# A change to a kernel

A Trainium2 kernel in raw Bass. Each change is traced through the code before it is run; then its result is given, and at the end why.

## The inputs

From the reference program:

~~~python
D_MODEL = 1024
BATCH = 1
SEQ = 1024
DEPTH = 2
DEC_BATCH = 8
DEC_SEQ = 4
PAST_LEN = 2048
PAGE_SIZE = 128
N_A = DEPTH // 2
N_B = DEPTH - N_A
POOL_WINDOWS = (2, 4, 8, 16)
N_POOL_GROUPS = len(POOL_WINDOWS)
W_A = 2 * D_MODEL
GW = W_A // N_POOL_GROUPS
POOL_BUF = max(POOL_WINDOWS) - 1
HEAD_DIM = 64
N_HEADS = D_MODEL // HEAD_DIM
W_B = N_HEADS * HEAD_DIM
Q_BLOCK = 128
EPS = 1e-6
NEG = -1e30
F_BIAS_CENTER = 3.0
kernel_name = 'yoco_pool_forgetting_attention_step'
_drawn_inputs = setup_inputs
def setup_inputs(seed: int = 0) -> dict:
    key = jax.random.key(seed)
    ks = jax.random.split(key, 24)
    f32 = jnp.float32
    n_pages = PAST_LEN // PAGE_SIZE
    n_used = DEC_BATCH * n_pages
    n_phys = n_used + n_used // 4
    nrm = lambda k, s, sc: jax.random.normal(k, s, f32) * sc
    page_table = jax.random.permutation(ks[0], n_phys)[:n_used].reshape(DEC_BATCH, n_pages).astype(jnp.int32)
    kv_w = jnp.concatenate([
        nrm(ks[1], (D_MODEL, 2 * W_B), D_MODEL ** -0.5),
        nrm(ks[2], (D_MODEL, N_HEADS), 0.1 * D_MODEL ** -0.5)], axis=1)
    return {
        'x_prompt': nrm(ks[3], (BATCH, SEQ, D_MODEL), 1.0),
        'x_sample': nrm(ks[4], (DEC_BATCH, DEC_SEQ, D_MODEL), 1.0),
        'state_pool': nrm(ks[5], (N_A, DEC_BATCH, POOL_BUF, W_A), 1.0),
        'cache_k': nrm(ks[6], (n_phys, PAGE_SIZE, N_HEADS, HEAD_DIM), 1.0),
        'cache_v': nrm(ks[7], (n_phys, PAGE_SIZE, N_HEADS, HEAD_DIM), 1.0),
        'cache_logf': jax.nn.log_sigmoid(F_BIAS_CENTER + nrm(ks[8], (n_phys, PAGE_SIZE, N_HEADS), 0.5)),
        'page_table': page_table,
        'c_prompt': nrm(ks[9], (BATCH, D_MODEL), 1.0),
        'c_sample': nrm(ks[10], (DEC_BATCH, D_MODEL), 1.0),
        'ada_w': nrm(ks[11], (DEPTH, D_MODEL, 3 * D_MODEL), 0.5 * D_MODEL ** -0.5),
        'ada_b': nrm(ks[12], (DEPTH, 3 * D_MODEL), 0.02),
        'pre_g': 1.0 + nrm(ks[13], (DEPTH, D_MODEL), 0.05),
        'post_g': 1.0 + nrm(ks[14], (DEPTH, D_MODEL), 0.05),
        'a_in_w': nrm(ks[15], (N_A, D_MODEL, 2 * W_A), D_MODEL ** -0.5),
        'a_grp_w': nrm(ks[16], (N_A, N_POOL_GROUPS, GW, GW), GW ** -0.5),
        'a_scale': 1.0 + nrm(ks[17], (N_A, W_A), 0.1),
        'a_out_w': nrm(ks[18], (N_A, W_A, D_MODEL), W_A ** -0.5),
        'kv_g': 1.0 + nrm(ks[19], (D_MODEL,), 0.05),
        'kv_w': kv_w,
        'f_b': F_BIAS_CENTER + nrm(ks[20], (N_HEADS,), 0.5),
        'b_in_w': nrm(ks[21], (N_B, D_MODEL, 2 * W_B), D_MODEL ** -0.5),
        'b_out_w': nrm(ks[22], (N_B, W_B, D_MODEL), W_B ** -0.5),
    }
def setup_inputs(seed=0):
    import zlib
    import numpy as np
    out = dict(_drawn_inputs(seed))
    spreads = {}
    factors = {'cache_logf': 3.233, 'post_g': 2.787}
    for name, (base, spread) in spreads.items():
        noise = np.random.default_rng([zlib.crc32(name.encode()), seed]).standard_normal(out[name].shape)
        drawn = base * np.exp(spread * noise) if base else spread * noise
        out[name] = __import__('jax').numpy.asarray(drawn.astype(out[name].dtype))
    for name, factor in factors.items():
        out[name] = (out[name] * factor).astype(out[name].dtype)
    return out
~~~

## The kernel

This version passes the check below. Parts that the changes do not touch are left out, as marked.

~~~python
from contextlib import ExitStack
import concourse.bass as bass
from concourse import mybir
ALU = mybir.AluOpType
ACT = mybir.ActivationFunctionType
AX_X = mybir.AxisListType.X
F32 = mybir.dt.float32
F32R = mybir.dt.float32r
I32 = mybir.dt.int32
P = 128
D = 1024
KD = D // P
SEQ = 1024
# ... lines 14 to 17 left out
T = SEQ + NS
TT = QB + 1
NCH = 3
CH = T // NCH
W_A = 2 * D
KA = W_A // P
WINDOWS = (2, 4, 8, 16)
NG = len(WINDOWS)
GT = KA // NG
HIST = max(WINDOWS) - 1
SEG = HIST + NT
UW = HIST + SEQ + NB * SEG
NCOND = 1 + NB
NH = 16
HD = 64
NP = NH // 2
PAGE = 128
NPG = 16
PAST = NPG * PAGE
NR = NH * NT
EPS = 1e-6
NEG = -1e30
# ... lines 40 to 45 stand in the diff
QUAD = 32
TOKEN_GROUPS = ((0, 1, 2), (3, 4, 5), (6, 7, 8))
def rows_of(i):
    return P if i < QB else NS
def stream_weight(sp, w, j, src):
    if j >= RAW:
# ... lines 52 to 66 stand in the diff
    hi, lo = w["hi"], w["lo"]
# ... lines 68 to 76 stand in the diff
    return acc[:, :, 0:CH]
def as_thirds(ap):
    return ap.rearrange("p (c t) -> p c t", c=NCH)
def build(nc, x_prompt, x_sample, state_pool, cache_k, cache_v, cache_logf, page_table, c_prompt,
          c_sample, ada_w, ada_b, pre_g, post_g, a_in_w, a_grp_w, a_scale, a_out_w, kv_g, kv_w,
          f_b, b_in_w, b_out_w, y_prompt, y_sample, pool_prompt, pool_sample, k_prompt, v_prompt,
          logf_prompt, k_sample, v_sample, logf_sample):
    ctx = ExitStack()
    n_phys = cache_k.shape[0]
    base = (nc.sbuf_base + 31) // 32 * 32
    top = nc.sbuf_usable_end // 32 * 32
    size = {F32: 4, F32R: 4, I32: 4}
    class Arena:
        def __init__(self, at):
            self.at = at
        def take(self, name, shape, dt=F32):
            n = size[dt]
            for d in shape[1:]:
                n *= d
            t = nc.alloc_sbuf_tensor_at(name, shape, dt, offset=self.at)
            self.at = (self.at + n + 31) // 32 * 32
            assert self.at <= top, (name, self.at - top)
            return t
    stage_sems = []
    def sem(name):
        stage_sems.append(nc.alloc_semaphore(name))
        return stage_sems[-1]
    s_pout = [nc.alloc_semaphore(f"s_pout{i}") for i in range(2)]
    s_tout = [nc.alloc_semaphore(f"s_tout{i}") for i in range(2)]
    s_lout = nc.alloc_semaphore("s_lout")
    s_xout = [nc.alloc_semaphore(f"s_xout{i}") for i in range(2)]
    def end_stage():
        nc.clear_and_free_semaphores(list(stage_sems))
        stage_sems.clear()
        nc.all_engine_barrier()
    def scratch(name, shape):
# ... lines 113 to 118 stand in the diff
    zT_d = scratch("zT_d", (NP, P, T))
    og_d = scratch("og_d", (NP, P, T))
    negF_d = scratch("negF_d", (NH, SEQ))
    G_d = scratch("G_d", (NB * NH, PAST + NS))
    x_p = x_prompt.rearrange("a (t p) d -> p (a t) d", p=P)
    x_s = x_sample.rearrange("b t d -> (b t) d")
    yp = y_prompt.rearrange("a (t p) d -> p (a t) d", p=P)
    ys = y_sample.rearrange("b t d -> (b t) d")
    kp = k_prompt.rearrange("a (t p) h d -> p (a t) (h d)", p=P)
    vp = v_prompt.rearrange("a (t p) h d -> p (a t) (h d)", p=P)
    ks = k_sample.rearrange("b t h d -> (b t) (h d)")
    vs = v_sample.rearrange("b t h d -> (b t) (h d)")
    lfp = logf_prompt.rearrange("a (t p) h -> p (a t) h", p=P)
    lfs = logf_sample.rearrange("b t h -> (b t) h")
    def w_tiles(mat, k0, kt, n0, n):
        return mat[k0 * P:(k0 + kt) * P, n0:n0 + n].rearrange("(k p) n -> p k n", p=P)
    keep = Arena(base)
    ident = keep.take("ident", [P, P])
    modA = keep.take("modA", [P, 2, KD, NCOND])
    modB = keep.take("modB", [P, 2, KD, NCOND])
    chan = keep.take("chan", [P, 3 * KD + KA])
# ... lines 140 to 145 left out
    actH = keep.take("actH", [P, KA, T], F32R)
    actL_at = keep.at
    actL = keep.take("actL", [P, KA, T], F32R)
# ... lines 149 to 151 left out
    upper = Arena(LF_at)
    LF = upper.take("LF", [P, NPG, NB * NH])
    early = Arena(act_at)
    qT = early.take("qT", [P, 2, SEQ])
    kT = early.take("kT", [P, 2, SEQ])
    Vt = early.take("Vt", [P, 2, QB, P])
    B_at = early.at
    B = early.take("B", [P, 2, PAST + NS])
    between_at = early.at
    early = Arena(actL_at)
    nF = early.take("nF", [P, 2, 2, SEQ])
    K_at = early.at
    K = early.take("K", [P, KR, D])
    q_s = early.take("q_s", [P, NP, NS])
    k_s = early.take("k_s", [P, NP, NS])
    early_at = early.at
    K_ahead = Arena(V_at).take("K_ahead", [P, VR, D])
    ps = ctx.enter_context(nc.psum_tensor("ps", [P, 8, BANK], F32))
    acc = [ps[:, 0:3, :], ps[:, 3:6, :]]
    def weight_ring(tag, arena):
# ... lines 172 to 178 stand in the diff
            "used": sem(f"w_used_{tag}"),
        }
    def chainer(name):
        s, n = sem(name), [0]
        def link(eng, ins):
            n[0] += 1
            ins.then_inc(s, 1)
            eng.wait_ge(s, n[0])
        return link
    def b_t(ap):
        return ap[:, :, 1:NCOND].unsqueeze(3).broadcast_to([P, KD, NB, NT])
    class NormedTranspose:
        BANKS = (6, 7, 2, 5)
        TMP = 4
        def bank(self, n):
            return self.BANKS[n % len(self.BANKS)]
        def __init__(self, tag, targets, tmp):
            self.targets, self.tmp = targets, tmp
            self.done = sem(f"done_{tag}")
            self.turned = sem(f"turned_{tag}")
            self.high = sem(f"high_{tag}")
            self.low = [sem(f"low{i}_{tag}") for i in range(2)]
            self.full = sem(f"full_{tag}")
            self.rounds = [(g, k) for g in range(QB // 4) for k in range(KD)]
        def parts(self, lo, hi):
            nt = len(self.targets)
            for n in range(lo, hi):
                g, k = self.rounds[n]
                for i, (k0, A, B) in enumerate(self.targets):
                    yield n * nt + i, k0, A, B, g, k, n
        def pe(self, pe, x_tok, x_ready, x_count, lo=0, hi=None):
            nt, hi = len(self.targets), len(self.rounds) if hi is None else hi
            for n in range(lo, hi):
# ... lines 212 to 220 left out
            if hi < n:
# ... lines 222 to 228 left out
        def act(self, act, lo=0, hi=None):
            for m, k0, A, B, g, k, n in self.parts(lo, len(self.rounds) if hi is None else hi):
                act.wait_ge(self.full, m + 1)
                act.copy(actH[:, k0 + k, g * BANK:(g + 1) * BANK], self.tmp[:, m % self.TMP, :]).then_inc(self.high, 1)
        def low_part(self, eng, m, k0, g, k):
            cols = slice(g * BANK, (g + 1) * BANK)
            eng.wait_ge(self.high, m + 1)
            eng.tensor_tensor(actL[:, k0 + k, cols], self.tmp[:, m % self.TMP, :],
                              actH[:, k0 + k, cols].bitcast(F32), ALU.subtract).then_inc(self.low[m % 2], 1)
        def pool(self, pool, lo=0, hi=None):
            for m, k0, A, B, g, k, n in self.parts(lo, len(self.rounds) if hi is None else hi):
                if m % 2:
                    self.low_part(pool, m, k0, g, k)
        def dve(self, dve, link, lo=0, hi=None):
            tmp, hi = self.tmp, len(self.rounds) if hi is None else hi
            every = [(k0, g, k) for _, k0, _, _, g, k, _ in self.parts(0, len(self.rounds))]
            for m, k0, A, B, g, k, n in self.parts(lo, hi):
                dve.wait_ge(self.turned, n + 1)
                src, t = ps[:, self.bank(n), :], tmp[:, m % self.TMP, :]
                if m >= self.TMP:
                    dve.wait_ge(self.low[m % 2], (m - self.TMP) // 2 + 1)
# ... lines 250 to 256 left out
            if hi < len(self.rounds):
                return
            m = len(every)
            dve.wait_ge(self.low[0], m // 2)
            dve.wait_ge(self.low[1], m // 2)
# ... lines 262 to 265 left out
            for k0, A, B in self.targets:
                hi, lo = (x[:, k0:k0 + KD, SEQ:T] for x in (actH, actL))
# ... lines 268 to 282 left out
                link(dve, dve.tensor_copy(hi, t3))
                dve.tensor_tensor(lo, t3, hi.bitcast(F32), ALU.subtract).then_inc(self.done, 1)
# ... lines 285 to 307 left out
    class GroupTranspose:
        def __init__(self, tag, targets, tmp):
            self.targets, self.tmp = targets, tmp
            self.turned, self.high, self.full = sem(f"turned_{tag}"), sem(f"high_{tag}"), sem(f"full_{tag}")
            self.low = [sem(f"low{i}_{tag}") for i in range(2)]
# ... lines 313 to 320 left out
        def lows(self, pe, m):
            for e in range(2):
                n = max([c for x, c in self.lower[:m] if x == e], default=0)
                if n:
                    pe.wait_ge(self.low[e], n)
        def parts(self, g):
            for k in range(KD):
                for i, (k0, A, B) in enumerate(self.targets):
                    m = (g * KD + k) * len(self.targets) + i
                    yield m, k0 + k, A, B, k, ps[:, self.bank(g, k), 0:len(TOKEN_GROUPS[g]) * P], g * KD + k + 1
        def last_parts(self, lo, hi):
            for q in range(lo, hi):
                i, k = q // KD, q % KD
                k0, A, B = self.targets[i]
                yield self.base + q, k0 + k, A, B, k, self.place(q), self.last * KD + i + q // 2 + 1
# ... lines 336 to 350 left out
        def pe_last(self, pe, lo, hi, x_tok, x_ready):
            pe.wait_ge(x_ready, 3 * len(TOKEN_GROUPS))
            for q in range(lo, hi):
# ... lines 354 to 367 left out
        def act(self, act, parts):
            for m, slot, A, B, k, src, turn in parts:
                c = self.cols(m)
                act.wait_ge(self.full, m + 1)
                act.copy(actH[:, slot, c], self.tmp[:, m % 4, 0:c.stop - c.start]).then_inc(self.high, 1)
        def low_part(self, eng, m, slot):
            c = self.cols(m)
            eng.wait_ge(self.high, m + 1)
            eng.tensor_tensor(actL[:, slot, c], self.tmp[:, m % 4, 0:c.stop - c.start],
                              actH[:, slot, c].bitcast(F32), ALU.subtract).then_inc(self.low[self.lower[m][0]], 1)
        def pool(self, pool, parts):
            for m, slot, A, B, k, src, turn in parts:
                if self.lower[m][0] == 1:
                    self.low_part(pool, m, slot)
        def dve(self, dve, parts):
            late = []
            for m, slot, A, B, k, src, turn in parts:
                c = self.cols(m)
                dve.wait_ge(self.turned, turn)
                if m >= 4:
                    e, count = self.lower[m - 4]
                    dve.wait_ge(self.low[e], count)
# ... lines 390 to 395 left out
                if self.lower[m][0] == 0:
                    late.append((m, slot))
                if len(late) > 1:
                    self.low_part(dve, *late.pop(0))
            for m, slot in late:
                self.low_part(dve, m, slot)
        def dve_sample(self, dve, i, link):
            k0, A, B = self.targets[i]
            for e, count in self.lower[self.base + (i + 1) * KD - 2:self.base + (i + 1) * KD]:
                dve.wait_ge(self.low[e], count)
# ... lines 406 to 410 left out
            hi, lo = (x[:, k0:k0 + KD, SEQ:T] for x in (actH, actL))
# ... lines 412 to 423 left out
            link(dve, dve.tensor_copy(hi, t3))
            dve.tensor_tensor(lo, t3, hi.bitcast(F32), ALU.subtract).then_inc(self.sampled, 1)
    def stage_front():
# ... lines 427 to 440 left out
        vrow = a.take("vrow", [3 * KD + KA, P])
# ... lines 442 to 455 left out
        histT = Arena(actL_at + (KD + GT + 2) * SLOT).take("histT", [P, KA, NB * HIST])
# ... lines 457 to 494 left out
        link_in, plink_in = chainer("dve_chain1"), chainer("pool_chain1")
        normed_in = NormedTranspose("l0", [(0, modA[:, 0], modB[:, 0])], tmp_in)
        HALF = len(normed_in.rounds) // 2
        U_s = [U[:, i, HIST + SEQ:UW].rearrange("p (b s) -> p b s", s=SEG) for i in range(2)]
        W_s = [win[:, i, HIST + SEQ:UW].rearrange("p (b s) -> p b s", s=SEG) for i in range(2)]
        X3 = (range(0, 3), range(3, 6), range(6, 9))
        tag, nk, layer = "t0", 2 * KD, 0
        targets = [(0, kvg, None), (KD, modA[:, 1], modB[:, 1])]
        a = Arena(rows_at)
        mov = Arena(a.at).take(f"mov_{tag}", [P, 4, T])
        first_mov = Arena(act_at + (KD + GT) * SLOT).take(f"mov0_{tag}", [P, 4, T])
        y = a.take(f"y_{tag}", [P, 3, D])
        x_in = a.take(f"x_in_{tag}", [P, 3, D])
        G = a.take(f"G_{tag}", [P, 2, D])
        postg_at = a.at
        postg = a.take(f"postg_{tag}", [P, D])
        junk = Arena(postg_at).take(f"junk_{tag}", [P, D])
        tmp = a.take(f"tmp_{tag}", [P, 4, 3 * P])
        ss = a.take(f"ss_{tag}", [P, 2, TT])
        rstd = a.take(f"rstd_{tag}", [P, 2, TT])
# ... lines 515 to 520 stand in the diff
        s_x = [sem(f"s_x{i}_{tag}") for i in range(3)]
        s_y, s_ya, s_yd = (sem(f"{n}_{tag}") for n in ("s_y", "s_ya", "s_yd"))
        s_ss, s_ss2, s_var, s_std = (sem(f"{n}_{tag}") for n in ("s_ss", "s_ss2", "s_var", "s_std"))
        s_scaled, s_new, s_xn, s_out = sem(f"s_scaled_{tag}"), sem(f"s_new_{tag}"), sem(f"s_xn_{tag}"), s_xout[0]
        link = chainer(f"dve_chain_{tag}")
# ... lines 526 to 531 stand in the diff
        fx = a.take("fx", [NH, T])
        fe = a.take("fe", [NH, T])
        lfT = a.take("lfT", [NH, T])
        F = a.take("F", [NH, SEQ])
        fb = a.take("fb", [NH, 1])
        lrow = a.take("lrow", [P, TT, NH])
        b = Arena(early_at)
        X = b.take("X", [NS, NB, NH])
        bm = b.take("bm", [NS, NB, NH])
        tsel = b.take("tsel", [NS, NT])
        one = b.take("one", [P, 1])
        G2 = b.take("G2", [P, NS])
        assert b.at <= actL_at + KD * T * 4
        LT = B[:, 0, 0:PAST + NT]
        kinds = [("k", p) for p in range(NP)] + [(x, p) for x in "vqz" for p in range(NP)]
        kinds.insert(2, ("f", 0))
        W = NH * HD
        col = {"k": (kv_w, 0), "v": (kv_w, W), "f": (kv_w, 2 * W), "q": (b_in_w[0], 0), "z": (b_in_w[0], W)}
        jobs += [w_tiles(col[x][0], 0, KD, col[x][1] + p * P, NH if x == "f" else P) for x, p in kinds]
        outputs = [x for x in kinds if x[0] != "f"]
# ... lines 552 to 555 left out
        LAST_KV = 2 * NP
        ROWS, LF_TURN, NEWF = LAST_KV + 2, LAST_KV + 6, LAST_KV + 9
# ... lines 558 to 579 left out
        def finished(eng, g, i):
            if i < 2:
                eng.wait_ge(s_y, 2 * g + i + 1)
            else:
                eng.wait_ge(w["used"], N_IN + nk * (g + 1))
# ... lines 585 to 590 left out
        def rest(dve, k):
            dve.wait_ge(s_high, k + 1)
            dve.tensor_tensor(actL[:, k, :], first_mov[:, k] if k < 4 else mov[:, k % 4],
                              actH[:, k, :].bitcast(F32), ALU.subtract).then_inc(s_low, 1)
        def early_high(act):
            act.wait_ge(w["used"], N_IN - 2)
            for k in range(4):
                cast(act, k)
        def early_low(dve, i):
            dve.wait_ge(w["used"], N_IN - 2)
            for k in (2 * i, 2 * i + 1):
                rest(dve, k)
        with nc.Block() as block:
            @block.sync
            def _(sp):
                def condition(r):
# ... lines 607 to 615 left out
                    buf, landed = ada[r % 3], s_ad[r % 3]
                    if k == KD:
                        for q, (l, c) in enumerate(COLS[n]):
                            sp.dma_start(buf[q * QUAD:q * QUAD + NCOND, 0:BANK],
                                         ada_b[l:l + 1, c:c + BANK].broadcast_to([NCOND, BANK])).then_inc(landed, 16)
                    elif n == 1:
                        for l in range(2):
                            sp.dma_start(buf[:, l * D:(l + 1) * D], ada_w[l][k * P:(k + 1) * P, 2 * D:3 * D]).then_inc(landed, 16)
                    else:
                        l = COLS[n][0][0]
                        sp.dma_start(buf[:, :], ada_w[l][k * P:(k + 1) * P, 0:2 * D]).then_inc(landed, 16)
# ... lines 627 to 634 left out
                    condition(r)
                for n in range(RAW):
                    stream_weight(sp, w, n, jobs_in[n])
                for r in range(6, KD + 1):
                    condition(r)
                sp.dma_start(x_tok[:, 6:QB, :], x_p[:, 6:QB, :]).then_inc(s_xin[2], 16)
                sp.dma_start(x_tok[0:NS, QB, :], x_s).then_inc(s_xin[2], 16)
                sp.dma_start(hist[:, :], state_pool[0].rearrange("b r c -> (b r) c")).then_inc(s_hist, 16)
                for n, src in enumerate(jobs_in):
                    if n >= RAW:
                        stream_weight(sp, w, n, src)
                    if n + 4 in PIECE:
                        condition(PIECE[n + 4])
                    if n in BIAS_LOAD:
                        condition(BIAS_LOAD[n])
                sp.wait_ge(s_ak, 3 * KD)
                for k in range(4):
                    sp.wait_ge(s_gout[k % 2], 16 * (k // 2 + 1))
                    sp.dma_start(first_mov[:, k], g_d[k]).then_inc(s_lead[k], 16)
                for g, tiles in enumerate(TOKEN_GROUPS):
# ... lines 655 to 660 stand in the diff
                                sp.wait_ge(s_pk, KA)
                            else:
                                sp.wait_ge(s_low, k + 1)
                            sp.wait_ge(s_gout[k % 2], 16 * ((k + 4) // 2 + 1))
                            sp.dma_start(mov[:, k % 4], g_d[k + 4]).then_inc(s_in[k % 4], 16)
                        if g == 0 and k == 8:
                            for i in range(2):
                                sp.wait_ge(s_gout[i], 16 * KA // 2)
                            sp.wait_ge(s_gates, 64)
                            sp.dma_start(G[:, 0, :], gate_d[layer, 0:1, :].broadcast_to([P, D])).then_inc(s_g, 16)
                            sp.dma_start(postg[:, :], post_g[layer:layer + 1, :].broadcast_to([P, D])).then_inc(s_g, 16)
                            for b in range(NB):
                                sp.dma_start(G[b * NT:(b + 1) * NT, 1, :],
                                             gate_d[layer, 1 + b:2 + b, :].broadcast_to([NT, D])).then_inc(s_gs, 16)
                        if k == nk - (1 if g == 0 else 2):
                            if g == 0:
                                sp.wait_ge(s_low, nk)
                            else:
# ... lines 679 to 684 stand in the diff
                def page(t):
                    sp.reg_load(reg, pt[0:1, t:t + 1])
                    return bass.ds(sp.snap(reg, min_val=0, max_val=n_phys - 1), 1)
                def stored(x):
                    return s_oout[order[x] % 2], 16 * (outs_before[x] + 1)
                def first_loads(j):
                    if j == 26:
                        sp.wait_ge(w["used"], N0 + LAST_KV + 1)
                        for t in range(KR):
                            sp.dma_start(K[:, t], cache_k[page(t)].rearrange("a k h d -> (a k) (h d)")).then_inc(s_first, 16)
                    elif j == 27:
                        sp.wait_ge(*stored(("k", 0)))
                        sp.wait_ge(*stored(("q", 0)))
                        sp.dma_start(qT[:, 0], qT_d[0, :, 0:SEQ]).then_inc(s_first, 16)
                        sp.dma_start(kT[:, 0], kT_d[0, :, 0:SEQ]).then_inc(s_first, 16)
                    elif j == 28:
                        sp.wait_ge(s_lout, 48)
                        for h in range(2):
                            sp.dma_start(nF[:, 0, h], negF_d[h:h + 1, :].broadcast_to([P, SEQ])).then_inc(s_first, 16)
                        sp.wait_ge(s_tout[turn[("v", 0)] % 2], 32 * (turn[("v", 0)] // 2 + 1))
# ... lines 705 to 728 left out
                for j in range(len(kinds)):
                    stream_weight(sp, w, N0 + j, jobs[N0 + j])
# ... lines 731 to 733 left out
                            sp.dma_start(fb[:, :], f_b.rearrange("(h a) -> h a", a=1)).then_inc(s_fb, 16)
                    for t in range(8 * (j - 3), min(8 * (j - 2), NB * NPG)) if j >= 3 else ():
                        sp.dma_start(LF[:, t % NPG, t // NPG * NH:(t // NPG + 1) * NH],
                                     cache_logf[page(t)].rearrange("a k h -> (a k) h")).then_inc(s_lfc, 16)
                    first_loads(j)
                sp.wait_ge(s_first, 16 * FIRST)
            @block.gpsimd
            def _(pool):
                pool.memset(ident[:, :], 0.0).then_inc(s_id, 1)
                pool.wait_ge(s_id, 1)
                pool.affine_select(out=ident[:, :], in_=ident[:, :], compare_op=ALU.not_equal, fill=1.0,
                                   base=0, pattern=[[-1, P]], channel_multiplier=1).then_inc(s_const, 1)
                pool.memset(scT[:, :, :], 0.0).then_inc(s_const, 1)
                for t in range(HIST):
                    pool.memset(inv[:, t:t + 1], 1.0 / (t + 1)).then_inc(s_inv, 1)
                split_range(pool, w, jobs_in, 0, 2)
                normed_in.pool(pool)
                pool.wait_ge(normed_in.turned, len(normed_in.rounds) + 1)
                for i in range(2):
# ... lines 753 to 761 stand in the diff
                plink(pool, pool.memset(v, 1.0))
                plink(pool, pool.affine_select(out=v, in_=v, compare_op=ALU.is_ge, fill=0.0, base=0,
# ... lines 764 to 770 stand in the diff
                    n, k = items[r]
                    pe.wait_ge(s_ad[r % 3], landings[r])
                    for q in range(4):
                        mm = pe.matmul(ps[q * QUAD:(q + 1) * QUAD, 4 if n == 0 else 6, :], scT[:, k, :],
                                       ada[r % 3][:, q * BANK:(q + 1) * BANK], start=k == 0, stop=k == KD - 1)
                    mm.then_inc(s_ak, 1)
                def turn_condition(n):
                    pe.wait_ge(s_mrow, n + 1)
                    r = n * (KD + 1) + KD
                    for i in range(BANK // P):
                        mm = pe.transpose(ps[:, 5 if n == 0 else 6, i * P:(i + 1) * P], ada[r % 3][:, i * P:(i + 1) * P],
                                          ident[:, :])
                    mm.then_inc(s_mT, 1)
                def turn_history(m):
                    if m >= 2:
                        pe.wait_ge(s_hc, m - 1)
                    for i in range(4):
                        j = 4 * m + i
                        mm = pe.transpose(ps[:, 6 + m % 2, i * NB * HIST:(i + 1) * NB * HIST], hist[:, j * P:(j + 1) * P],
                                          ident[0:NB * HIST, 0:NB * HIST])
# ... lines 791 to 807 left out
                pe.transpose(ps[:, 5, BANK // 2:BANK // 2 + 3 * KD + KA], vrow[:, :],
                             ident[0:3 * KD + KA, 0:3 * KD + KA]).then_inc(s_vT, 1)
# ... lines 810 to 813 left out
                def step(n, c, k):
                    for p, (wt, act) in enumerate((("hi", actH), ("hi", actL), ("lo", actH))):
                        mm = pe.matmul(acc[n][:, c, 0:CH], w[wt][:, n, k, :], act[:, k, c * CH:(c + 1) * CH],
# ... lines 817 to 823 left out
                for m in range(2 * HALF):
                    c, k = m // HALF, m % HALF
                    pe.wait_ge(normed_in.low[m % 2], m // 2 + 1)
                    for n in range(2):
                        if m == 0:
                            pe.wait_ge(w["split"], n + 1)
# ... lines 830 to 834 left out
                for n in range(2):
# ... lines 836 to 839 left out
                    mm.then_inc(w["used"], 1)
                late = 1
                for n, (kind, gr, i) in enumerate(kinds_in):
# ... lines 843 to 845 left out
                    was, gw, iw = kinds_in[n - 2]
                    pe.wait_ge({"u": s_U, "z": s_sz, "m": s_gated}[was], gw * GT + iw + 1)
                    if kind == "m":
                        pe.wait_ge(s_pl, (gr + 1) * GT)
                        product(pe, w, n, GT, acc[n % 2], actH, actL, PH)
                    else:
                        product(pe, w, n, KD, acc[n % 2], actH, actL, 0)
                    if n == 2:
                        pe.wait_ge(s_hc, 4)
                        finish_tile(0)
                    if late is not None:
                        finish_tile(late)
                    late = j if kind == "u" else None
                    if n in PIECE:
                        if PIECE[n] == 2 * (KD + 1):
                            pe.wait_ge(s_mrow, 2)
                        condition(PIECE[n])
                    if n == 43:
                        turn_condition(2)
                for g, tiles in enumerate(TOKEN_GROUPS):
# ... lines 866 to 874 stand in the diff
                                pe.wait_ge(s_gated, KA if n else KA - 1)
                            if k == 0 and n == 3:
                                pe.wait_ge(s_pkfree, 2 * KA)
                            if k == 0 and n >= 4:
                                pe.wait_ge(s_ya, n - 3)
                                pe.wait_ge(s_yd, n - 3)
                                if i == 0 and g >= 2:
                                    pe.wait_ge(normed.full, len(targets) * KD * (g - 1))
                            for s, (act, wt) in enumerate(((actH, hi), (actH, lo), (actL, hi))):
                                for c in range(2):
                                    mm = pe.matmul(ps[0:rows_of(t), 2 * (n % 4) + c, :], act[:, k, at],
                                                   wt[:, c * BANK:(c + 1) * BANK],
                                                   start=k == 0 and s == 0, stop=k == nk - 1 and s == 2)
                            if i < 2 and k == nk - 1:
                                mm.then_inc(s_y, 1)
                        mm.then_inc(w["used"], 1)
                        if g and 5 <= k < 5 + KD:
                            normed.pe(pe, g - 1, k - 5, x_in, s_xn)
                def turn_forget(i):
                    pe.wait_ge(s_lfc, 16 * NB * NPG)
                    if i >= 2:
                        pe.wait_ge(s_LT, i - 1)
                    else:
                        pe.wait_ge(s_lrow, 1)
                    for g in range(4):
                        mm = pe.transpose(ps[:, 6 + i % 2, g * P:(g + 1) * P], LF[:, 4 * i + g, :], ident[:, :])
# ... lines 901 to 907 stand in the diff
                                mm = pe.matmul(acc[n][:, c, 0:CH], wt[:, k, :], act[:, k, c * CH:(c + 1) * CH],
                                               start=k == 0 and p == 0, stop=k == KD - 1 and p == 2)
                    return mm
                pe.wait_ge(s_ya, TT)
                pe.wait_ge(s_yd, TT)
                normed.lows(pe, normed.base)
                for n in range(2):
                    first_chunks(n, (0, 1))
                normed.pe_last(pe, 0, KD, x_in, s_xn)
                normed.pe_sample(pe, 0, x_in)
                normed.lows(pe, normed.base + KD)
                pe.wait_ge(normed.sampled, 1)
                for n in range(2):
                    first_chunks(n, (2,)).then_inc(w["used"], 1)
                    normed.pe_last(pe, KD + 4 * n, KD + 4 * n + 4, x_in, s_xn)
                normed.pe_sample(pe, 1, x_in)
                pe.wait_ge(normed.sampled, 2)
                late = kinds[0]
                for n, x in enumerate(kinds):
                    if n == 1:
# ... lines 928 to 938 left out
                    if n == LAST_KV + 1:
                        normed.lows(pe, len(normed.lower))
                    product(pe, w, N0 + n, KD, acc[n % 2], actH, actL, 0 if x[0] in "kvf" else KD)
# ... lines 942 to 965 left out
            def _(act):
# ... lines 967 to 1008 left out
                for n, (kind, gr, i) in enumerate(kinds_in):
                    j = gr * GT + i
                    A = acc[n % 2]
# ... lines 1012 to 1014 left out
                    act.wait_ge(w["used"], n + 1)
                    if kind == "u":
# ... lines 1017 to 1020 left out
                        act.copy(U[:, j % 2, HIST:HIST + 2 * CH].rearrange("p (c t) -> p c t", c=2),
                                 A[:, 0:2, 0:CH])
                        act.copy(U[:, j % 2, HIST + 2 * CH:HIST + SEQ], A[:, 2, 0:SEQ - 2 * CH])
                        act.copy(U_s[j % 2][:, :, HIST:SEG],
                                 A[:, 2, SEQ - 2 * CH:CH].rearrange("p (b t) -> p b t", b=NB)).then_inc(s_U, 1)
# ... lines 1026 to 1045 left out
                for k in range(4, nk):
                    if k == KD:
                        act.wait_ge(w["used"], N_IN)
# ... lines 1049 to 1085 left out
                for n, x in enumerate(kinds):
# ... lines 1087 to 1095 left out
                    act.wait_ge(w["used"], N0 + n + 1)
# ... lines 1097 to 1100 left out
                    dst, src = as_thirds(o[:, m % 2]), thirds(acc[n % 2])
# ... lines 1102 to 1124 left out
            def _(dve):
# ... lines 1126 to 1161 left out
                link_in(dve, dve.tensor_copy(chan[:, :], ps[:, 5, BANK // 2:BANK // 2 + 3 * KD + KA]))
# ... lines 1163 to 1176 left out
                for n, (kind, gr, i) in enumerate(kinds_in):
                    j = gr * GT + i
                    u = U[:, j % 2]
                    if kind == "u":
# ... lines 1181 to 1188 left out
                        while step < size_w:
                            lo = 2 * step - 1
                            link_in(dve, dve.tensor_tensor(win[:, at, lo:UW], src[:, lo:UW], src[:, lo - step:UW - step], ALU.add))
# ... lines 1192 to 1195 left out
                        link_in(dve, dve.scalar_tensor_tensor(
                            out=pooled[:, 0:SEQ], in0=src[:, HIST:HIST + SEQ], scalar=1.0 / size_w,
                            in1=u[:, HIST:HIST + SEQ], op0=ALU.mult, op1=ALU.subtract))
                        cut = size_w - 1
                        link_in(dve, dve.tensor_tensor(pooled[:, 0:cut], src[:, HIST:HIST + cut], inv[:, 0:cut], ALU.mult))
                        link_in(dve, dve.tensor_tensor(pooled[:, 0:cut], pooled[:, 0:cut], u[:, HIST:HIST + cut], ALU.subtract))
                        dve.scalar_tensor_tensor(
                            out=pooled[:, SEQ:T].rearrange("p (b t) -> p b t", b=NB), in0=ws[:, :, HIST:SEG],
                            scalar=1.0 / size_w, in1=U_s[j % 2][:, :, HIST:SEG], op0=ALU.mult,
                            op1=ALU.subtract).then_inc(s_pooled, 1)
# ... lines 1206 to 1211 left out
                        dve.tensor_tensor(actL[:, PH + i, :], pooled[:, :], actH[:, PH + i, :].bitcast(F32),
                                          ALU.subtract).then_inc(s_pl, 1)
                    elif kind == "m":
                        if n >= N_IN - 2:
                            early_low(dve, n - N_IN + 2)
                        dve.wait_ge(w["used"], n + 1)
# ... lines 1218 to 1220 left out
                        dve.scalar_tensor_tensor(out=as_thirds(gated[:, j % 2]), in0=thirds(acc[n % 2]),
# ... lines 1222 to 1227 left out
                for k in range(4, nk):
                    if k == KD:
                        dve.wait_ge(w["used"], N_IN)
                    rest(dve, k)
                for i in range(2):
                    dve.wait_ge(s_pout[i], 32 * KA // 2)
# ... lines 1234 to 1273 left out
                for n, x in enumerate(kinds):
                    if x[0] == "f":
                        dve.wait_ge(w["used"], N0 + n + 1)
                        dve.wait_ge(s_fb, 16)
                        dve.tensor_scalar(as_thirds(fx[:, :]), acc[n % 2][0:NH, :, 0:CH], fb[:, 0:1], None,
# ... lines 1279 to 1282 left out
                        dve.tensor_tensor(lfT[:, :], fx[:, :], fe[:, :], ALU.subtract).then_inc(s_lf, 1)
# ... lines 1284 to 1313 left out
                dve.tensor_scalar(LT[:, 0:PAST], LT[:, 0:PAST], LT[:, n - 1:n], -1.0, ALU.subtract, ALU.mult).then_inc(s_FG, 1)
                dve.tensor_scalar(G2[:, :].rearrange("p (b t) -> p b t", b=NB),
                                  LT[:, PAST:n].unsqueeze(1).broadcast_to([P, NB, NT]), LT[:, n - 1:n], -1.0,
                                  ALU.subtract, ALU.mult).then_inc(s_FG, 1)
    def stage_attention():
# ... lines 1319 to 1357 left out
        raw = tiles("raw_l", K_at, 7) + tiles("raw7_l", qblk_at, 1)
# ... lines 1359 to 1452 left out
        sides_before = [sum(side_work(x) is not None for x in range(s)) for s in range(STEPS + 1)]
# ... lines 1454 to 1471 left out
        with nc.Block() as block:
            @block.sync
            def _(sp):
# ... lines 1475 to 1516 left out
                for _, what, t in loads:
# ... lines 1518 to 1526 left out
                    elif what == "W":
                        sp.wait_ge(s_sc, PAGES // KG)
                        sp.dma_start(raw[t][:, :], b_out_w[0][t * P:(t + 1) * P, :]).then_inc(s_raw[t], 16)
# ... lines 1530 to 1552 left out
                sp.dma_start(raw[7][:, :], b_out_w[0][7 * P:8 * P, :]).then_inc(s_raw[7], 16)
# ... lines 1554 to 1571 left out
            def _(pool):
# ... lines 1573 to 1587 left out
                pool.tensor_scalar(nmask[:, :], mpre[:, 0, :], 1.0, -NEG, ALU.subtract, ALU.mult).then_inc(s_c, 1)
# ... lines 1589 to 1601 left out
                def split_weight(k):
                    pool.wait_ge(s_raw[k], 16)
                    pool.tensor_copy(w_hi[k][:, :], raw[k][:, :]).then_inc(s_wh, 1)
                    pool.wait_ge(s_wh, k + 1)
                    pool.tensor_tensor(w_lo[k][:, :], raw[k][:, :], w_hi[k][:, :].bitcast(F32), ALU.subtract).then_inc(s_split, 1)
                def split_gated(k):
# ... lines 1608 to 1611 left out
                    pool.tensor_tensor(og_lo[k][:, :], og_in[k][:, :], og_hi[k][:, :].bitcast(F32),
                                       ALU.subtract).then_inc(s_first_lo, 1)
# ... lines 1614 to 1618 left out
                for R in range(RN):
# ... lines 1620 to 1625 left out
                    if R in EARLY_ROUNDS:
                        k, gated = divmod(EARLY_ROUNDS.index(R), 2)
# ... lines 1628 to 1639 left out
            def _(pe):
# ... lines 1641 to 1778 left out
                def passes(t, k):
                    r, at = rows_of(t), slice(t * P, t * P + rows_of(t))
                    for n, (og, wt) in enumerate(((og_hi, w_hi), (og_hi, w_lo), (og_lo, w_hi))):
                        for c in range(2):
                            mm = pe.matmul(ps[0:r, 2 * PAIR[t] + c, :], og[k][:, at], wt[k][:, c * BANK:(c + 1) * BANK],
                                           start=k == 0 and n == 0, stop=k == KD - 1 and n == 2)
                    return mm
                def sample_strips():
                    pe.wait_ge(s_raw[7], 16)
                    for i in range(KD // 4):
                        for c in range(2):
                            for q in range(4):
                                k = 4 * i + q
                                mm = pe.matmul(ps[q * QUAD:(q + 1) * QUAD, 2 * PART + c, :], ogs[:, k, :],
                                               raw[k][:, c * BANK:(c + 1) * BANK], start=i == 0, stop=i == KD // 4 - 1)
# ... lines 1794 to 1914 left out
            def _(dve):
# ... lines 1916 to 2026 left out
                for k in range(EARLY, KD):
                    dve.wait_ge(s_high, k - EARLY + 1)
                    dve.tensor_tensor(og_lo[k][:, :], og_in[k][:, :] if k < STORED else ogp[:, k % 2, :],
                                      og_hi[k][:, :].bitcast(F32), ALU.subtract).then_inc(s_low, 1)
# ... lines 2031 to 2080 left out
~~~

## The check

Each version is built for the chip and then run in the instruction-level simulator with its race detector on. The run must end, and the outputs must be finite and agree with the reference within bounds. A version can fail by a data race, a semaphore race, a deadlock, NaN or inf, wrong values, a read of memory that it has not written, or a refusal by the build. The simulator fills memory that was never written with NaN and refuses most reads of bytes that still belong to an earlier tile.

## Change 1, to the kernel above

~~~diff
--- before.py
+++ after.py
@@ -40,6 +40,7 @@
 BANK = 512
 RAW = 2
 SPL = 2
+LOW = 3
 XR = 3
 KR = 3
 VR = 4
@@ -52,15 +53,15 @@
         sp.wait_ge(w["split"], j - RAW + 1)
     sp.dma_start(w["raw"][:, j % RAW, 0:src.shape[1], 0:src.shape[2]], src).then_inc(
         w["landed"][j % RAW], 16)
-def split_range(pool, w, jobs, lo, hi):
+def split_range(pool, w, jobs, lo, hi, fewer=0):
     for j in range(lo, hi):
         kt = jobs[j].shape[1]
-        raw, high, low = (w[n][:, j % r, 0:kt, :] for n, r in (("raw", RAW), ("hi", SPL), ("lo", SPL)))
+        raw, high, low = (w[n][:, j % r, 0:kt, :] for n, r in (("raw", RAW), ("hi", SPL), ("lo", LOW)))
         pool.wait_ge(w["landed"][j % RAW], 16 * (j // RAW + 1))
         if j >= SPL:
             pool.wait_ge(w["used"], j - SPL + 1)
         pool.tensor_copy(high, raw).then_inc(w["hi_ready"], 1)
-        pool.wait_ge(w["hi_ready"], j + 1)
+        pool.wait_ge(w["hi_ready"], j + 1 - fewer)
         pool.tensor_tensor(low, raw, high.bitcast(F32), ALU.subtract).then_inc(w["split"], 1)
 def product(pe, w, j, kt, acc, act_hi, act_lo, k0, first=True, last=True, moving_ready=None):
     pe.wait_ge(w["split"], j + 1)
@@ -68,9 +69,9 @@
     for k in range(kt):
         if moving_ready is not None:
             pe.wait_ge(moving_ready, k0 + k + 1)
-        for s, (wt, act) in enumerate(((hi, act_hi), (hi, act_lo), (lo, act_hi))):
+        for s, (wt, act, slot) in enumerate(((hi, act_hi, j % SPL), (hi, act_lo, j % SPL), (lo, act_hi, j % LOW))):
             for c in range(NCH):
-                mm = pe.matmul(acc[:, c, 0:CH], wt[:, j % SPL, k, :], act[:, k0 + k, c * CH:(c + 1) * CH],
+                mm = pe.matmul(acc[:, c, 0:CH], wt[:, slot, k, :], act[:, k0 + k, c * CH:(c + 1) * CH],
                                start=first and k == 0 and s == 0, stop=last and k == kt - 1 and s == 2)
     mm.then_inc(w["used"], 1)
 def thirds(acc):
@@ -113,6 +114,7 @@
         return nc.dram_tensor(name, shape, F32, kind="Internal").ap()
     gate_d = scratch("gate_d", (2, NCOND, D))
     g_d = scratch("g_d", (KA, P, T))
+    low_d = scratch("low_d", (KA, P, D))
     x1_d = scratch("x1_d", (TT, P, D))
     qT_d = scratch("qT_d", (NP, P, T))
     kT_d = scratch("kT_d", (NP, P, T))
@@ -172,7 +174,7 @@
         return {
             "raw": arena.take(f"w_raw_{tag}", [P, RAW, KD, P]),
             "hi": arena.take(f"w_hi_{tag}", [P, SPL, KD, P], F32R),
-            "lo": arena.take(f"w_lo_{tag}", [P, SPL, KD, P], F32R),
+            "lo": arena.take(f"w_lo_{tag}", [P, LOW, KD, P], F32R),
             "landed": [sem(f"w_landed_{tag}{i}") for i in range(RAW)],
             "hi_ready": sem(f"w_hi_ready_{tag}"),
             "split": sem(f"w_split_{tag}"),
@@ -515,6 +517,7 @@
         N_IN = len(jobs_in)
         jobs = jobs_in + [a_out_w[0][k * P:(k + 1) * P, :].rearrange("p (a n) -> p a n", a=KD) for g in TOKEN_GROUPS for k in range(nk)]
         s_in = [sem(f"s_in_{tag}{i}") for i in range(4)]
+        s_lowst, s_lowld = sem("s_lowst"), [sem(f"s_lowld{i}") for i in range(LOW)]
         s_lead = [sem(f"s_lead_{tag}{i}") for i in range(4)]
         s_high, s_low = sem(f"s_high_{tag}"), sem(f"s_low_{tag}")
         s_g, s_gs, s_G, s_init = (sem(f"{n}_{tag}") for n in ("s_gin", "s_gsin", "s_G", "s_init"))
@@ -526,6 +529,24 @@
         normed = GroupTranspose(tag, targets, tmp)
         LAST = len(TOKEN_GROUPS) - 1
         N0 = len(jobs)
+        def kept(j):
+            g, k = divmod(j - N_IN, nk)
+            return 0 <= j - N_IN < N0 - N_IN and (g == 0 and k % 2 == 0 or g == 1 and k % 2 == 1)
+        def loaded(j):
+            g, k = divmod(j - N_IN, nk)
+            return 0 <= j - N_IN < N0 - N_IN and (g == 1 and k % 2 == 0 or g == 2)
+        def kept_up_to(j):
+            return sum(kept(x) for x in range(N_IN, j + 1))
+        def loads_up_to(j):
+            return sum(loaded(x) for x in range(N_IN, j + 1) if x % LOW == j % LOW)
+        def keep_low(sp, j):
+            sp.wait_ge(w["split"], j + 1)
+            sp.dma_start(low_d[(j - N_IN) % nk], w["lo"][:, j % LOW].rearrange("p a n -> p (a n)").bitcast(F32)).then_inc(s_lowst, 16)
+        def load_low(sp, j):
+            k = (j - N_IN) % nk
+            sp.wait_ge(w["used"], j - LOW + 1)
+            sp.wait_ge(s_lowst, 16 * kept_up_to(max(x for x in range(N_IN, j) if kept(x) and ((x - N_IN) % nk == k or x == j - LOW))))
+            sp.dma_start(w["lo"][:, j % LOW].rearrange("p a n -> p (a n)").bitcast(F32), low_d[k]).then_inc(s_lowld[j % LOW], 16)
         a = Arena(rows_at)
         o = a.take("o", [P, 2, T])
         tk = a.take("tk", [P, 2, TT, P])
@@ -655,6 +676,10 @@
                     for k in range(nk):
                         j = N_IN + g * nk + k
                         stream_weight(sp, w, j, jobs[j])
+                        if kept(j - RAW):
+                            keep_low(sp, j - RAW)
+                        if loaded(j - 1):
+                            load_low(sp, j - 1)
                         if g == 0 and k < nk - 4:
                             if k == 0:
                                 sp.wait_ge(s_pl, KA)
@@ -679,6 +704,7 @@
                                 sp.wait_ge(normed.turned, g * KD)
                             for i, t in enumerate(tiles):
                                 sp.dma_start(x_in[0:rows_of(t), i, :], x_p[:, t, :] if t < QB else x_s).then_inc(s_x[i], 16)
+                load_low(sp, N0 - 1)
                 sp.dma_start(pt[:, :], page_table.rearrange("(a b) g -> a (b g)", a=1)).then_inc(s_pt, 16)
                 sp.wait_ge(s_pt, 16)
                 reg = sp.alloc_register("page4")
@@ -753,9 +779,19 @@
                     pool.memset(U[:, i, 0:HIST], 0.0).then_inc(s_pad, 1)
                     pool.memset(win[:, i, :], 0.0).then_inc(s_pad, 1)
                 split_range(pool, w, jobs_in, 2, len(jobs_in))
-                split_range(pool, w, jobs, N_IN, N0 + 2)
+                for j in range(N_IN, N0):
+                    pool.wait_ge(w["landed"][j % RAW], 16 * (j // RAW + 1))
+                    pool.wait_ge(w["used"], j - SPL + 1)
+                    raw, hi, lo = (w[n][:, j % r].rearrange("p a n -> p (a n)") for n, r in (("raw", RAW), ("hi", SPL), ("lo", LOW)))
+                    pool.tensor_copy(hi, raw).then_inc(w["split"] if loaded(j) else w["hi_ready"], 1)
+                    if not loaded(j):
+                        pool.wait_ge(w["hi_ready"], j + 1 - sum(loaded(x) for x in range(N_IN, j)))
+                        if kept(j - LOW):
+                            pool.wait_ge(s_lowst, 16 * kept_up_to(j - LOW))
+                        pool.tensor_tensor(lo, raw, hi.bitcast(F32), ALU.subtract).then_inc(w["split"], 1)
+                split_range(pool, w, jobs, N0, N0 + 2, sum(loaded(x) for x in range(N_IN, N0)))
                 normed.pool(pool, normed.last_parts(0, KD))
-                split_range(pool, w, jobs, N0 + 2, N0 + LAST_KV + 4)
+                split_range(pool, w, jobs, N0 + 2, N0 + LAST_KV + 4, sum(loaded(x) for x in range(N_IN, N0)))
                 pool.memset(one[:, :], 1.0).then_inc(s_cst, 1)
                 pool.memset(B[:, 0, PAST:PAST + NS], 0.0).then_inc(s_cst, 1)
                 v = bm[:, :, :]
@@ -764,7 +800,7 @@
                                                pattern=[[-NT, NB], [0, NH]], channel_multiplier=1))
                 pool.affine_select(out=v, in_=v, compare_op=ALU.is_ge, fill=0.0, base=NT - 1,
                                    pattern=[[NT, NB], [0, NH]], channel_multiplier=-1).then_inc(s_cst, 1)
-                split_range(pool, w, jobs, N0 + LAST_KV + 4, len(jobs))
+                split_range(pool, w, jobs, N0 + LAST_KV + 4, len(jobs), sum(loaded(x) for x in range(N_IN, N0)))
             @block.tensor
             def _(pe):
                 def condition(r):
@@ -866,9 +902,11 @@
                     for k in range(nk):
                         j = N_IN + g * nk + k
                         pe.wait_ge(w["split"], j + 1)
+                        if loaded(j):
+                            pe.wait_ge(s_lowld[j % LOW], 16 * loads_up_to(j))
                         if g == 0:
                             pe.wait_ge(s_low, k + 1)
-                        hi, lo = (w[n][:, j % SPL].rearrange("p a n -> p (a n)") for n in ("hi", "lo"))
+                        hi, lo = (w[n][:, j % r].rearrange("p a n -> p (a n)") for n, r in (("hi", SPL), ("lo", LOW)))
                         for i, t in enumerate(tiles):
                             n, at = 3 * g + i, slice(t * P, t * P + rows_of(t))
                             if k == 0 and n < 3:
@@ -901,7 +939,7 @@
                     mm.then_inc(s_lT5, 1)
                 def first_chunks(n, chunks):
                     pe.wait_ge(w["split"], N0 + n + 1)
-                    hi, lo = (w[name][:, (N0 + n) % SPL] for name in ("hi", "lo"))
+                    hi, lo = (w[name][:, (N0 + n) % r] for name, r in (("hi", SPL), ("lo", LOW)))
                     for c in chunks:
                         for k in range(KD):
                             for p, (wt, act) in enumerate(((hi, actH), (hi, actL), (lo, actH))):
~~~

### Trace

1. Hunks in order.
 - `LOW = 3`; `split_range` puts low halves in slot `j % LOW` and waits `hi_ready >= j + 1 - fewer`.
 - `product` reads `lo` at `j % LOW` and `hi` at `j % SPL`.
 - DRAM scratch `low_d (KA, P, D)` is new.
 - The ring's `lo` grows from 2 to 3 slots.
 - `s_lowst` (one semaphore) and `s_lowld` (three) are new.
 - Helpers `kept`, `loaded`, `kept_up_to`, `loads_up_to`, `keep_low`, `load_low` are new.
 - SP issues stores and loads of low halves inside the output-weight loop, plus `load_low(sp, N0 - 1)` after it.
 - Pool's loop over `N_IN..N0-1` is written out; loaded jobs only cast. Later `split_range` calls pass `fewer`.
 - PE waits `s_lowld` for loaded jobs and uses the new low slots; `first_chunks` likewise.

2. Numbers. `kinds_in` holds u, z and m for 16 tiles each, which agrees with `N_IN + nk * (g + 1)` and with `n == 43` near its end, so N_IN = 48, nk = 16, N0 = 96. Kept jobs are 48, 50, ..., 62 and 65, 67, ..., 79, sixteen stores. Loaded jobs are 64, 66, ..., 78 and 80..95, 24 loads.

3. Are the `hi_ready` counts right? Job 65 has one loaded job before it, so it waits 66 - 1 = 65, and 64 unloaded jobs (0..63) plus itself make 65. Job 96 waits 97 - 24 = 73: 72 unloaded jobs precede it and it is the 73rd. The counts hold. `split` still rises once per job, by the cast for a loaded job and by the subtraction otherwise, both on Pool.

4. Can a raw or hi slot be overwritten early? Raw job j waits `split >= j - 1`, after Pool's last read of j - 2. Hi waits `used >= j - 1`, after PE finished j - 2. Both are closed by those waits.

5. Can PE read a low slot before the load lands? Load 64 goes to slot 1 with `s_lowld[1]`; PE waits 16. Load 67 does not exist; 70 is next in slot 1 and PE waits 32. Load 70 waits `used >= 68`, after PE consumed job 67 and so 64. Near the end, 92 and 95 share slot 2: 95 waits `used >= 93`, after PE waited for load 92. Only one load per semaphore is in flight, so partial increments cannot mix here.

6. Does SP order cause a cycle? Loop 65 does stream 65 (needs `split >= 64`), then `load_low(64)` needing `used >= 62`. PE reaches that without load 64. Pool at 65 waits for store 62, which SP issues in loop 64 after `split >= 63`. Load 68 is issued in loop 69 and needs store 65, issued in loop 67. Load 80 in loop 81 needs store 77, issued in loop 79. Load 82 needs store 79, issued in loop 81. Load 95 follows the loop. The `normed.turned` wait at g = 1, k = 14 (job 78) needs PE through k = 12, job 76, whose load was issued in loop 77. No cycle shows.

7. Does the stored data match? `low_d` row k is written once: even k from group 0, odd k from group 1. The job sources depend on k only, so rows read later hold the same low half. The `rearrange` of a 1024-wide low slot fits `(P, D)`. DMA between F32 views has no cast. Values agree if each store ends before its slot is rewritten and before its row is read.

8. That last condition rests on `s_lowst`. The writer is `keep_low`: `sp.wait_ge(w["split"], j + 1)` and then a DMA with `.then_inc(s_lowst, 16)`. The waiter in Pool is `pool.wait_ge(s_lowst, 16 * kept_up_to(j - LOW))`. Question: when Pool waits for store n, can store n + 1 already be in flight?
 First trip: store 48 is issued in SP loop 50, after `split >= 49`. Pool job 50 ends with `split = 51`. SP loop 52 needs only `split >= 51`, streams 52 and issues store 50. Pool meanwhile takes job 51: `kept(48)` is true, and it waits `s_lowst >= 16` before overwriting slot 0, which store 48 reads. Job 51 contributes to `split` only after this wait, so store 50 can be issued beforehand.

9. Does some other wait force store 48 to finish before store 50 goes out? Between loops 50 and 52 SP waits on `w["split"]`, `s_low`, `s_gout`; none depends on store 48, and Pool has no `s_lowst` wait before job 51. Issuing both on the SP queue does not help: the Trainium skill's page on DMA bandwidth and descriptors says completion is not FIFO per issuing engine, and that two DMAs in flight sharing a semaphore can meet a wait with a mixture of their increments. By the count alone, then, 9 engine increments of store 48 and 7 of store 50 could make 16 on `s_lowst`. The count alone does not identify its store.

10. Middle trip: Pool job 53 waits 32 for store 50, while store 52 needs only `split >= 53`, reached by job 52. By the count alone, the same mixture on `s_lowst` is possible. The overlap on `s_lowst` repeats on each group-0 trip.

11. The reading side: `load_low(64)` waits `s_lowst >= 16 * 1`, and by loop 65 SP has issued the stores through 62. The count on the one semaphore is intermediate there too. Load 95 waits 16 * 16, the full total, and is sound.

12. By contrast, the other streams in the printed code split such counts: `w["landed"][j % RAW]`, `s_ad[r % 3]`, `s_gout[k % 2]`, `s_in[k % 4]`. `s_first`, at its printed wait, is read at its full total. `s_lowst` alone is printed with intermediate waits over overlapping DMAs.

13. Space: the ring grows by one slot, KD * P * 4 = 4096 bytes per partition. The ring's placement is in left-out lines, so that total cannot be formed. Pool's cast and subtraction touch SBUF only and are legal.

14. Weighing: slots, counts, data and progress hold. The unordered increments on `s_lowst` are met first, at Pool's job 51. The semaphore itself is the fault. The forecast is a semaphore race on `s_lowst`.

Verdict before the run: it fails with a semaphore race (chance of passing: 14 in 100).

### Result

The version failed with a semaphore race.

~~~text
SemaphoreRace: SP (I-425) waits for semaphore $165 s_lowst >= 144, which can be met by SP (I-413) (incremented it to 144) and also by SP (I-422) (incremented it to 160): on hardware the wait may pass after either.
~~~

## Trying a fix

Step 11 names the side of the fault, the loads' waits on `s_lowst`. In the message, `load_low(68)` waits `s_lowst` >= 144, nine stores through job 65; the tenth, job 67's, raises it to 160 and SP issues it earlier in loop 69. Alternate stores need alternate semaphores, for Pool's waits too.

~~~diff
--- before.py
+++ after.py
@@ -518,5 +518,5 @@
         jobs = jobs_in + [a_out_w[0][k * P:(k + 1) * P, :].rearrange("p (a n) -> p a n", a=KD) for g in TOKEN_GROUPS for k in range(nk)]
         s_in = [sem(f"s_in_{tag}{i}") for i in range(4)]
-        s_lowst, s_lowld = sem("s_lowst"), [sem(f"s_lowld{i}") for i in range(LOW)]
+        s_lowst, s_lowld = [sem(f"s_lowst{i}") for i in range(2)], [sem(f"s_lowld{i}") for i in range(LOW)]
         s_lead = [sem(f"s_lead_{tag}{i}") for i in range(4)]
         s_high, s_low = sem(f"s_high_{tag}"), sem(f"s_low_{tag}")
@@ -540,11 +540,14 @@
         def loads_up_to(j):
             return sum(loaded(x) for x in range(N_IN, j + 1) if x % LOW == j % LOW)
+        def low_stored(j):
+            n = kept_up_to(j) - 1
+            return s_lowst[n % 2], 16 * (n // 2 + 1)
         def keep_low(sp, j):
             sp.wait_ge(w["split"], j + 1)
-            sp.dma_start(low_d[(j - N_IN) % nk], w["lo"][:, j % LOW].rearrange("p a n -> p (a n)").bitcast(F32)).then_inc(s_lowst, 16)
+            sp.dma_start(low_d[(j - N_IN) % nk], w["lo"][:, j % LOW].rearrange("p a n -> p (a n)").bitcast(F32)).then_inc(low_stored(j)[0], 16)
         def load_low(sp, j):
             k = (j - N_IN) % nk
             sp.wait_ge(w["used"], j - LOW + 1)
-            sp.wait_ge(s_lowst, 16 * kept_up_to(max(x for x in range(N_IN, j) if kept(x) and ((x - N_IN) % nk == k or x == j - LOW))))
+            sp.wait_ge(*low_stored(max(x for x in range(N_IN, j) if kept(x) and ((x - N_IN) % nk == k or x == j - LOW))))
             sp.dma_start(w["lo"][:, j % LOW].rearrange("p a n -> p (a n)").bitcast(F32), low_d[k]).then_inc(s_lowld[j % LOW], 16)
         a = Arena(rows_at)
@@ -788,5 +791,5 @@
                         pool.wait_ge(w["hi_ready"], j + 1 - sum(loaded(x) for x in range(N_IN, j)))
                         if kept(j - LOW):
-                            pool.wait_ge(s_lowst, 16 * kept_up_to(j - LOW))
+                            pool.wait_ge(*low_stored(j - LOW))
                         pool.tensor_tensor(lo, raw, hi.bitcast(F32), ALU.subtract).then_inc(w["split"], 1)
                 split_range(pool, w, jobs, N0, N0 + 2, sum(loaded(x) for x in range(N_IN, N0)))
~~~

In group 0, store n + 2 follows `split` from a Pool job that waited for store n; in group 1, SP itself waits for store n in a load before issuing store n + 2. Each semaphore therefore has one unconfirmed store. A load that waits only for its newer store counts its row's store in the same wait, on the same semaphore. One more semaphore is taken. A fault hidden behind the race remains the main risk. Chance of passing: 86 in 100.

The patched version passed the check.

The run confirms the two-semaphore version in the simulator's check; it was not run on a chip. The patch cures the fault: it takes one more semaphore and adds no wait. Pool's waits at the odd jobs 51 to 63 are changed too, though no run tested that hunk alone. The name `load_low(68)` rests on N_IN = 48, which the trace infers, since the lines that build `kinds_in` are left out. `s_lowld` needs no mending: one load per semaphore is in flight.

## Why change 1 failed

The Trainium skill's page on DMA bandwidth and descriptors gives the rule: two DMAs in flight sharing one semaphore can meet a wait by a mixture, and completion is not FIFO per issuing engine. Before the change no printed DMA read a low slot, and the wait on `used` protected it. At the reported pair, load 68 writes low slot 2, which store 65 reads. Both go out on the SP queue, and within one ring the load's write comes after the store's read. Across engines nothing orders them, so harm there depends on how the two DMAs are spread.

The trace in hindsight. The forecast was right, with the real cause. Steps 8 and 9 gave its form, one `s_lowst`, two stores in flight, mixed increments, but at Pool's waits; the reported wait is on step 11's reading side.

Step 14's "met first, at Pool's job 51" is not borne out: the report names an SP wait, which fits load 68. No run shows the Pool pair. Step 10's "each group-0 trip" is loose: Pool's waits lie at the odd jobs 51 to 63, where `kept(j - LOW)` holds. Job 65 also waits, for store 62, but the next store needs job 65's own `split`.

Step 6 had load 68 and store 65 in hand but tested them only for a cycle. Step 13 left the space total open; the build got past it.

To carry over. When a change adds DMAs that share one semaphore and waits for intermediate counts, check for each wait whether a DMA on that semaphore that the wait does not count can be issued before those it counts have finished, including when issuer and waiter are the same queue.
